# A change to a kernel

A Trainium2 kernel in raw Bass. Each change is traced through the code before it is run; then its result is given, and at the end why.

## The inputs

From the reference program:

~~~python
D_MODEL = 1024
BATCH = 1
SEQ = 1024
DEPTH = 1
DEC_BATCH = 8
DEC_SEQ = 1
PAST_LEN = 8192
PAGE_SIZE = 128
N_META = 16
RMS_EPS = 1e-6
MLA_HEADS = 16
Q_LORA = 384
KV_LORA = 256
NOPE_DIM = 64
ROPE_DIM = 32
V_DIM = D_MODEL // MLA_HEADS
ROPE_THETA = 10000.0
Q_BLOCK = 128
MLA_SCALE = (NOPE_DIM + ROPE_DIM) ** -0.5
NEG_BIG = -1e30
GDN_HEADS = 8
GDN_DK = 128
GDN_DV = D_MODEL // GDN_HEADS
GDN_KEY = GDN_HEADS * GDN_DK
GDN_VAL = GDN_HEADS * GDN_DV
GDN_QKV = 2 * GDN_KEY + GDN_VAL
CONV_W = 4
CHUNK = 64
N_GROUPS = 4
EXPERTS_PER_GROUP = 8
N_EXPERTS = N_GROUPS * EXPERTS_PER_GROUP
TOP_K = 2
D_EXPERT = 256
MOE_BLOCK = 128
OFF_KV = Q_LORA
OFF_QKV = OFF_KV + KV_LORA + ROPE_DIM
OFF_Z = OFF_QKV + GDN_QKV
OFF_B = OFF_Z + GDN_VAL
OFF_A = OFF_B + GDN_HEADS
OFF_GM = OFF_A + GDN_HEADS
OFF_GG = OFF_GM + D_MODEL
D_IN = OFF_GG + D_MODEL
IN_SPLITS = [OFF_KV, OFF_QKV, OFF_Z, OFF_B, OFF_A, OFF_GM, OFF_GG]
kernel_name = 'hybrid_mla_gdn_hmoe_step'
~~~

The reference program's inputs, by name, type and shape:

~~~text
x_prompt: float32 [1, 1024, 1024]
x_sample: float32 [8, 1, 1024]
cache_kv_latent: float32 [1, 640, 128, 256]
cache_k_rope: float32 [1, 640, 128, 32]
page_table: int32 [8, 64]
state_conv: float32 [1, 8, 3, 3072]
state_gdn: float32 [1, 8, 8, 128, 128]
meta_tokens: float32 [16, 1024]
norm_mix: float32 [1, 1024]
w_in: float32 [1, 1024, 6832]
q_norm: float32 [1, 384]
w_uq: float32 [1, 384, 16, 96]
kv_norm: float32 [1, 256]
w_uk: float32 [1, 256, 16, 64]
w_uv: float32 [1, 256, 16, 64]
conv_w: float32 [1, 4, 3072]
a_log: float32 [1, 8]
dt_bias: float32 [1, 8]
gdn_norm: float32 [1, 128]
w_out: float32 [1, 1024, 1024]
norm_ffn: float32 [1, 1024]
w_group: float32 [1, 1024, 4]
b_group: float32 [1, 4]
w_router: float32 [1, 1024, 32]
b_router: float32 [1, 32]
w_gate: float32 [1, 32, 1024, 256]
w_up: float32 [1, 32, 1024, 256]
w_down: float32 [1, 32, 256, 1024]
norm_final: float32 [1024]
~~~

## The kernel

This version passes the check below. Parts that the changes do not touch are left out, as marked.

~~~python
from contextlib import ExitStack
import concourse.bass as bass
from concourse import mybir
F32 = mybir.dt.float32
I32 = mybir.dt.int32
F32R = mybir.dt.float32r
BF16 = mybir.dt.bfloat16
ALU = mybir.AluOpType
ACT = mybir.ActivationFunctionType
AX_X = mybir.AxisListType.X
P = 128
D = 1024
KD = D // P
NS = 8
META = 16
SEQ = 1024
PROMPT = META + SEQ
ROWS = NS + PROMPT
HEAD_ROWS = NS + META
NT = 1 + SEQ // P
TILES = [(0, HEAD_ROWS)] + [(HEAD_ROWS + P * i, P) for i in range(NT - 1)]
CHUNKS = [(NS, META)] + TILES[1:]
EPS = 1e-6
HEADS = 16
QL = 384
KQ = QL // P
CL = 256
NOPE = 64
ROPE = 32
HALF = ROPE // 2
QK = NOPE + ROPE
# ... lines 32 to 44 left out
EXPERTS = GROUPS * PER_GROUP
DE = 256
BLOCKS = (2 * ROWS + EXPERTS * (P - 1) + P - 1) // P
SLOTS = BLOCKS * P
BANK = 512
# ... lines 50 to 64 left out
    def sb(self, name, shape, dt=F32):
        return self.stack.enter_context(self.nc.sbuf_tensor(name, shape, dt))
    def ps(self, name, shape):
        return self.stack.enter_context(self.nc.psum_tensor(name, shape, F32))
    def sem(self, name):
        self.sems.append(self.nc.alloc_semaphore(name=name))
        return self.sems[-1]
# ... lines 72 to 77 left out
def chained(eng, sem):
    count = [0]
    def link(ins):
        count[0] += 1
        ins.then_inc(sem, 1)
        eng.wait_ge(sem, count[0])
# ... lines 84 to 88 left out
        last = nc.tensor.matmul(out, lhs[a], rhs[b], start=(start and i == 0), stop=(stop and i == 2))
    return last
def load_constants(k):
# ... lines 92 to 98 left out
    with k.scope() as s:
        rows = s.sb("vec_rows", [P, P])
# ... lines 101 to 103 left out
        with nc.Block() as block:
            @block.sync
            def _(sp):
# ... lines 107 to 109 left out
                sp.dma_start(rows[V_CONV:V_MIX, :], d["conv_w"].rearrange("a w (j p) -> (a w j) p", p=P)).then_inc(c_loaded, 16)
                sp.dma_start(rows[V_MIX:V_Q, :], d["norm_mix"].rearrange("a (j p) -> (a j) p", p=P)).then_inc(c_loaded, 16)
                sp.dma_start(rows[V_Q:V_GDN, :], d["q_norm"].rearrange("a (j p) -> (a j) p", p=P)).then_inc(c_loaded, 16)
                sp.dma_start(rows[V_GDN:V_GDN + 1, :], d["gdn_norm"]).then_inc(c_loaded, 16)
            @block.vector
            def _(dve):
# ... lines 116 to 118 left out
                nc.vector.memset(rows[:], 0.0).then_inc(c_zero, 1)
# ... lines 120 to 122 left out
            def _(pe):
                pe.wait_ge(c_loaded, 6 * 16)
                nc.tensor.transpose(turned[:], rows[:], k.ident[:]).then_inc(c_turned, 1)
def normalise_input(k):
    nc, d = k.nc, k.dram
    with k.scope() as s:
# ... lines 129 to 135 left out
        zeroed, masked, hi_kept, lo_made = (s.sem(f"na_{n}") for n in ("zeroed", "masked", "hi_kept", "lo_made"))
        squared, meaned, inverted, rooted, scaled, turn_done, kept = (s.sem(f"na_{n}") for n in (
            "squared", "meaned", "inverted", "rooted", "scaled", "turned", "kept"))
        with nc.Block() as block:
            @block.sync
            def _(sp):
                for t, (r0, n) in enumerate(TILES):
# ... lines 143 to 145 left out
                    if t == 0:
                        sp.dma_start(x[0:NS, 0, :], d["x_sample"].rearrange("b t d -> (b t) d")).then_inc(loaded[0], 16)
                        sp.dma_start(x[NS:HEAD_ROWS, 0, :], d["meta_tokens"]).then_inc(loaded[0], 16)
# ... lines 149 to 151 left out
            def _(pool):
                nc.gpsimd.memset(k.qd[:, 0, :], 0.0)
                nc.gpsimd.memset(k.kvd[:, 0, :], 0.0).then_inc(zeroed, 1)
            @block.scalar
            def _(act):
# ... lines 157 to 160 left out
                def keep_hi(t):
                    r0, n = TILES[t]
                    act.wait_ge(masked, t + 1)
                    nc.scalar.copy(k.hT_hi[:, :, r0:r0 + n], m[:, :, 0:n]).then_inc(hi_kept, 1)
# ... lines 165 to 175 left out
            def _(dve):
# ... lines 177 to 189 left out
                for t, (r0, n) in enumerate(TILES):
                    dve.wait_ge(squared, t + 1)
                    nc.vector.tensor_scalar(mean[0:n, t:t + 1], ss[0:n, t:t + 1], 1.0 / D, EPS,
                                            ALU.mult, ALU.add).then_inc(meaned, 1)
# ... lines 194 to 213 left out
def project_input(k):
    nc, d = k.nc, k.dram
    w_in = d["w_in"][0].rearrange("(c p) n -> p c n", p=P)
    projT = d["projT"].rearrange("(g c) p t -> g p c t", c=4)
    with k.scope() as s:
# ... lines 219 to 229 stand in the diff
                (OFF_BA, 2 * GH, [(r0, n, t) for t, (r0, n) in enumerate(CHUNKS)] + [(0, NS, NT)],
                 lambda n, t: k.ba[0:n, t, :])]
        token_units = sum(len(j[2]) for j in jobs)
        assert token_units % 2 == 0
        J = len(jobs)
        runs = [(OFF_QKV, 0, 2, ACT.Copy), (OFF_QKV + 2 * BANK, 2, 4, ACT.Copy), (OFF_QKV + 6 * BANK, 6, 2, ACT.Silu), (OFF_G, 8, 4, ACT.Sigmoid)]
        with nc.Block() as block:
            @block.sync
            def _(sp):
                def load(before, c0, n, first):
                    for x in range(4):
                        if not first or x >= 2:
                            sp.wait_ge(w_split, before * 4 + (x - 1))
                        sp.dma_start(piece[:, x % 2, :, 0:n], w_in[:, 2 * x:2 * x + 2, bass.ds(c0, n)]).then_inc(piece_loaded[x % 2], 16)
                for i, (c0, n, tiles, _) in enumerate(jobs):
                    load(i, c0, n, i == 0)
# ... lines 246 to 250 left out
            def _(pe):
# ... lines 252 to 262 left out
                for _, g0, ng, _ in runs:
                    with pe.Fori(0, ng // 2) as i:
                        for h in range(2):
                            slot = (J + h) % 2
# ... lines 267 to 276 left out
            def _(dve):
                def split_weights(slot, n, before):
                    for x in range(4):
# ... lines 280 to 286 left out
                        nc.vector.tensor_tensor(w_lo[:, slot, 2 * x:2 * x + 2, 0:n], mine, m[:, :, 0:n], ALU.subtract).then_inc(w_split, 1)
# ... lines 288 to 297 left out
            def _(act):
                unit = 0
                for i, (c0, n, tiles, to) in enumerate(jobs):
                    for r0, m, t in tiles:
                        act.wait_ge(acc_ready, unit + 1)
                        nc.scalar.activation(to(m, t), acc[0:m, unit % 2, 0, 0:n], ACT.Copy).then_inc(acc_kept, 1)
                        unit += 1
                for _, g0, ng, func in runs:
                    with act.Fori(0, ng // 2) as i:
                        for h in range(2):
                            if g0:
                                act.wait_ge(stored[h], i * 16 + 16 * (g0 // 2))
                            for c4 in range(4):
                                u = 4 * (g0 + h) + c4
                                act.wait_ge(acc_ready, i * 8 + (token_units + u + 1))
                                for b, (a0, a1) in enumerate(SPANS):
                                    last = nc.scalar.activation(out[:, h, c4, a0:a1], acc[:, u % 2, b, 0:a1 - a0], func)
# ... lines 315 to 323 stand in the diff
                            pool.wait_ge(acc_kept, i * 8 + (token_units + 4 * (g0 + h) + 4))
                            pool.dma_start(projT[bass.ds(i * 2 + (g0 + h), 1)].rearrange("g p c t -> p (g c) t"),
                                           out[:, h]).then_inc(stored[h], 16)
# ... lines 327 to 332 stand in the diff
        state_rows = s.sb("cv_state_rows", [3 * NS, 3 * D])
        stateT = s.sb("cv_stateT", [P, GC, 3 * NS])
        x = s.sb("cv_x", [P, 4, ROWS])
        y = s.sb("cv_y", [P, 4, ROWS])
        tail = s.sb("cv_tail", [NS, 3 * D])
        tail_p = s.sb("cv_tail_p", [3, 3 * D])
        norm = s.sb("cv_norm", [P, 4, ROWS])
        tail_ps = s.ps("cv_tail_ps", [NS, 2, BANK])
        sum_ps = s.ps("cv_sum_ps", [P, 2, 3, BANK])
# ... lines 342 to 354 left out
        with nc.Block() as block:
# ... lines 356 to 369 left out
            def _(dve):
# ... lines 371 to 380 left out
                for j in range(GC):
# ... lines 382 to 386 left out
                    for i in range(3):
# ... lines 388 to 391 left out
                        nc.vector.scalar_tensor_tensor(out=yj[:, 0:NS], in0=earlier(j, 2 - i), scalar=w(j, 2 - i),
                                                       in1=yj[:, 0:NS], op0=ALU.mult, op1=ALU.add).then_inc(
# ... lines 394 to 421 left out
            def _(pe):
# ... lines 423 to 438 left out
                for j in range(GC):
# ... lines 440 to 443 left out
                    nc.tensor.transpose(tail_ps[0:3, j % 2, P:2 * P], x[:, j % 4, ROWS - 3:], k.ident[:]).then_inc(tail_turned, 1)
                    if j in BATCH:
                        sums(BATCH[j])
def gdn_gates(k):
    nc, d = k.nc, k.dram
    NB = NT + 1
    with k.scope() as s:
# ... lines 451 to 456 left out
        loaded, step, acted = s.sem("gg_loaded"), s.sem("gg_step"), s.sem("gg_acted")
        sums = s.sem("gg_sums")
        sums_kept, diffed = s.sem("gg_sums_kept"), s.sem("gg_diffed")
        with nc.Block() as block:
# ... lines 461 to 494 left out
            def _(pe):
# ... lines 496 to 499 left out
                nc.tensor.matmul(t_ps[:, 0, :], k.ones[0:META, :], k.g[0:META, 0, :], start=True, stop=True).then_inc(sums, 1)
def gdn_prompt(k):
    nc, d = k.nc, k.dram
    with k.scope() as s:
        levels = s.sb("gp_levels", [P, 7, P])
        S = s.sb("gp_state", [P, GH, DK])
# ... lines 506 to 509 left out
        consts, zeroed = s.sem("gp_consts"), s.sem("gp_zeroed")
# ... lines 511 to 527 left out
        with nc.Block() as block:
# ... lines 529 to 541 left out
            def _(pe):
# ... lines 543 to 547 left out
                for c in range(NT):
# ... lines 549 to 581 left out
                    for l in range(1, LV[c]):
# ... lines 583 to 598 left out
                        if l == 2:
# ... lines 600 to 602 left out
                            else:
                                pe.wait_ge(zeroed, 1)
# ... lines 605 to 625 left out
            def _(dve):
                nc.vector.memset(S[:], 0.0).then_inc(zeroed, 1)
                dve.wait_ge(consts, 16)
                for c in range(NT):
# ... lines 630 to 647 left out
                    nc.vector.tensor_tensor(ktok[0:n], ps[0][0:n], k.left[0:n, c, :].unsqueeze(2).to_broadcast([n, GH, P]), ALU.mult).then_inc(ktok_kept, 1)
# ... lines 649 to 655 left out
                    for l in range(1, LV[c]):
# ... lines 657 to 663 left out
                        if l == 2:
# ... lines 665 to 668 left out
                            nc.vector.tensor_tensor(r[0:n], r[0:n], k.beta[0:n, c, :].unsqueeze(2).to_broadcast([n, GH, P]), ALU.mult).then_inc(r_ready, 1)
# ... lines 670 to 672 left out
                    nc.vector.tensor_tensor(S[:], decayed[:], ps[2][:], ALU.add).then_inc(S_ready, 1)
            @block.gpsimd
            def _(pool):
                pool.wait_ge(consts, 16)
                pool.wait_ge(zeroed, 1)
                for c in range(NT):
                    sl, n = cols(c)
                    pool.wait_ge(local, 4 * c + 4)
                    for l in range(LV[c]):
# ... lines 682 to 686 left out
                        nc.gpsimd.tensor_tensor(B[0:n, :, 0:n], LT[0:n, :, 0:n],
                                                levels[0:n, l, 0:n].unsqueeze(1).to_broadcast([n, GH, n]), ALU.mult).then_inc(masked, 1)
                        if l == 1:
                            pool.wait_ge(exps, 2 * c + 1)
                            for i, to in ((GH, kg), (0, qg)):
                                nc.gpsimd.tensor_tensor(to[:, :, 0:n], k.convT[:, i:i + GH, sl], row_exp[:, :, 0:n], ALU.mult).then_inc(scaled_k, 1)
                        if l == 2:
                            if c:
                                pool.wait_ge(S_ready, c)
                            nc.gpsimd.tensor_tensor(decayed[:], S[:], k.total_exp[:, c, :].unsqueeze(2).to_broadcast([P, GH, DK]), ALU.mult).then_inc(S_decayed, 1)
# ... lines 697 to 718 left out
def gdn_sample(k):
# ... lines 720 to 722 left out
    with k.scope() as s:
        S = k.sample_state
# ... lines 725 to 734 left out
        rows = s.ps("gs_rows", [pairs, 2, P])
        upd = s.ps("gs_upd", [P, 2, 4, P])
        loaded, stored = s.sem("gs_loaded"), s.sem("gs_stored")
        pe_step, step, scaled, owned, updated, added = (s.sem(f"gs_{n}") for n in ("pe_step", "step", "scaled", "owned", "updated", "added"))
        with nc.Block() as block:
# ... lines 740 to 749 left out
            def _(pe):
# ... lines 751 to 753 left out
                nc.tensor.transpose(rows[:, 0, :], kq[:, 0], k.ident[:]).then_inc(pe_step, 1)
# ... lines 755 to 759 left out
                nc.tensor.transpose(rows[:, 1, :], delta[:], k.ident[:]).then_inc(pe_step, 1)
# ... lines 761 to 766 left out
            def _(pool):
                pool.wait_ge(step, 2)
                pool.wait_ge(pe_step, 2)
                for h in range(GH):
                    nc.gpsimd.tensor_tensor(S[:, :, h, :], S[:, :, h, :], gb[:, 0, h, :].unsqueeze(2).to_broadcast([P, NS, DK]), ALU.mult).then_inc(scaled, 1)
            @block.vector
            def _(dve):
# ... lines 774 to 792 left out
                V.tensor_tensor(oT[:], qs[:], t[:], ALU.add).then_inc(step, 1)
                dve.wait_ge(pe_step, 3)
                V.tensor_copy(drow[:], rows[:, 1, :]).then_inc(step, 1)
                dve.wait_ge(step, 7)
                def pick(g):
                    if g >= 2:
                        dve.wait_ge(updated, g - 1)
                    V.tensor_tensor(own[:, g % 2], drow[:].unsqueeze(1).to_broadcast([pairs, 4, P]),
                                    k.ident[0:pairs, 4 * g:4 * g + 4].unsqueeze(2).to_broadcast([pairs, 4, P]), ALU.mult).then_inc(owned, 1)
                pick(0)
                for g in range(N4):
# ... lines 804 to 809 left out
                    V.tensor_tensor(mine, mine, upd[:, g % 2], ALU.add).then_inc(added, 1)
# ... lines 811 to 816 left out
        squared, summed, logged, rooted, step, done = (s.sem(f"ge_{n}") for n in ("squared", "summed", "logged", "rooted", "step", "done"))
# ... lines 818 to 875 left out
def mla_latents(k):
    nc, d = k.nc, k.dram
    with k.scope() as s:
# ... lines 879 to 886 left out
        loaded, step, acted, turn_done, turn_kept = (s.sem(f"ml_{n}") for n in ("loaded", "step", "acted", "turned", "kept"))
        stored = s.sem("ml_stored")
        with nc.Block() as block:
            @block.sync
            def _(sp):
# ... lines 892 to 896 left out
                for c in range(KQ):
                    sp.dma_start(k.wuq[:, c, :, 0:QK], d["w_uq"][0, c * P:(c + 1) * P]).then_inc(k.w_loaded, 16)
                sp.dma_start(k.wuk[:], d["w_uk"][0].rearrange("(c p) h n -> p c (h n)", p=P)).then_inc(k.w_loaded, 16)
                sp.dma_start(k.turns_of[NOPE:P, :], d["c_ropeT"]).then_inc(k.w_loaded, 16)
                sp.wait_ge(step, 7)
                lat, ro = kvd[:, :, 0:CL], pad[:, :, NOPE:QK]
                for name, src, w in (("latent", lat, CL), ("rope", ro, ROPE)):
                    op, os = d[f"new_{name}_prompt"][0, 0], d[f"new_{name}_sample"][0, :, 0, :]
                    sp.dma_start(os, src[0:NS, 0, :]).then_inc(stored, 16)
                    sp.dma_start(op[0:META], src[NS:HEAD_ROWS, 0, :]).then_inc(stored, 16)
                    sp.dma_start(op[META:].rearrange("(t p) c -> p t c", p=P), src[:, 1:, :]).then_inc(stored, 16)
                sp.wait_ge(stored, 16 * 6)
            @block.vector
            def _(dve):
# ... lines 911 to 915 left out
                cos, sin = rope[:, :, 0:HALF], rope[:, :, HALF:ROPE]
# ... lines 917 to 932 left out
                for t, (r0, n) in enumerate(TILES):
# ... lines 934 to 937 left out
                    nc.vector.tensor_tensor(k.qlT[:, :, r0:r0 + n], bank[:, 1, 0:KQ * P].rearrange("p (c r) -> p c r", c=KQ)[:, :, 0:n],
                                            k.vecT[:, V_Q:V_GDN].unsqueeze(2).to_broadcast([P, KQ, n]), ALU.mult).then_inc(turn_kept, 1)
            @block.scalar
            def _(act):
                act.wait_ge(step, 1)
                act.wait_ge(loaded, 64)
                at = 0
                for t, (r0, n) in enumerate(TILES):
                    for i, (src, w) in enumerate(((kvd, CL), (qd, QL))):
                        if at:
                            act.wait_ge(acted, at)
# ... lines 949 to 953 left out
            def _(pe):
                pe.wait_ge(step, 7)
                for t, (r0, n) in enumerate(TILES):
# ... lines 957 to 961 left out
                    nc.tensor.transpose(bank[0:QK, 0, 2 * P:2 * P + n], pad[0:n, t, :], eye)
                    for c in range(KQ):
                        last = nc.tensor.transpose(bank[:, 1, c * P:c * P + n], qd[0:n, t, c * P:(c + 1) * P], eye)
                    last.then_inc(turn_done, 1)
def attend_prompt(k):
    nc, d = k.nc, k.dram
    PAIRS = HEADS // 2
    PER = 2 * NT
# ... lines 970 to 999 stand in the diff
            hp, i = divmod(u, PER)
            t, a = divmod(i, 2)
            n = CHUNKS[t][1]
            kl = META + P * t
            base = 0 if a == 0 else 3 * BANK - max(0, kl - 2 * BANK)
            return hp, t, a, n, kl, base
        groups, first = [], []
        for u in range(U):
# ... lines 1008 to 1011 left out
        def keys(j):
            return (0, META) if j == 0 else (META + P * (j - 1), P)
        def pieces(a, b):
            while a < b:
                e = min(b, (a // BANK + 1) * BANK)
                yield a, e
                a = e
# ... lines 1019 to 1026 stand in the diff
                def load(hp):
                    sp.dma_start(gm[:, hp % 2, NS:], d["projT"][GM0 + hp, :, NS:]).then_inc(pair_loaded[hp % 2], 16)
                    sp.dma_start(mix[:, hp % 2, NS:], d["mixT"][hp, :, NS:]).then_inc(pair_loaded[hp % 2], 16)
                sp.dma_start(future32[:], d["c_future"]).then_inc(loaded, 16)
                load(0)
                load(1)
                for hp in range(PAIRS):
                    sp.wait_ge(mixed, NT * (hp + 1))
                    sp.dma_start(d["mixT"][hp, :, NS:], mix[:, hp % 2, NS:]).then_inc(pair_stored[hp % 2], 16)
                    if hp + 2 < PAIRS:
                        sp.wait_ge(pair_stored[hp % 2], 16 * (hp // 2 + 1))
                        load(hp + 2)
                for i in range(2):
                    sp.wait_ge(pair_stored[i], 16 * PAIRS // 2)
            @block.gpsimd
# ... lines 1042 to 1060 stand in the diff
                    mixes[0] += 1
                    pool.wait_ge(gated, w + 1)
                    pool.wait_ge(roped, turns[0])
                    mine = mix[:, hp % 2, r0:r0 + n]
                    nc.gpsimd.tensor_tensor(mine, mine, og[:, w % 2, 0:n], ALU.add).then_inc(mixed, 1)
                for i in range(4):
# ... lines 1067 to 1077 stand in the diff
                    if u >= 5 and u % 2 == 1:
                        mix_in((u - 5) // 2)
# ... lines 1080 to 1102 stand in the diff
                                nc.tensor.matmul(mid[:, a * HEAD_ROWS:(a + 1) * HEAD_ROWS], k.wuq[:, c, 2 * hp + a, :], k.qlT[:, c, 0:HEAD_ROWS],
                                                 start=(c == 0), stop=(c == KQ - 1))
                        for c in range(2):
                            last = nc.tensor.matmul(mid[:, 2 * HEAD_ROWS:2 * HEAD_ROWS + META], k.wuk[:, c, hp * P:(hp + 1) * P], k.latT[:, c, NS:HEAD_ROWS],
                                                    start=(c == 0), stop=(c == 1))
                    last.then_inc(mid_made, 1)
                def make_values(j):
# ... lines 1110 to 1113 left out
                    for b in range(2):
                        for c in range(2):
                            last = nc.tensor.matmul(sc[0:n, 3 * (j % 2) + b, :], k.latT[:, c, r0:r0 + n], k.wuv[:, c, b * BANK:(b + 1) * BANK],
                                                    start=(c == 0), stop=(c == 1))
                    last.then_inc(v_made, 1)
                def scores(u, middle):
                    hp, t, a, n, kl, base = shape(u)
                    r0, slot = CHUNKS[t][0], 2 * (hp % 2) + a
# ... lines 1122 to 1128 stand in the diff
                            last = nc.tensor.matmul(scf[0:n, x:e], eye[0:n, 0:n], future[0:n, x - m0:e - m0], start=False, stop=True, skip_group_check=True)
                    return last
                def has_middle(u):
                    return shape(u)[4] > 2 * BANK
# ... lines 1133 to 1142 left out
                def values(w):
                    hp, t = divmod(w, NT)
# ... lines 1145 to 1148 left out
                    for j in range(t + 1):
                        kn = keys(j)[1]
                        for a in range(2):
                            h = 2 * hp + a
                            last = nc.tensor.matmul(op[a * NOPE:(a + 1) * NOPE, 0:n], val[0:kn, j, h * NOPE:(h + 1) * NOPE],
# ... lines 1154 to 1157 left out
                for j in range(NT):
                    make_values(j)
                    if j < STEPS:
                        make(0, j)
                pe.wait_ge(v_kept_a, NT)
                pe.wait_ge(v_kept_v, NT)
# ... lines 1164 to 1217 stand in the diff
                    dve.wait_ge(scored, u + 1)
                    nc.vector.reduce_max(mx[0:n, i:i + 1], scf[0:n, base:base + kl], AX_X).then_inc(maxed, 1)
                    dve.wait_ge(maxed, u + 1)
                    nc.vector.tensor_scalar(nm[0:n, i:i + 1], mx[0:n, i:i + 1], -MLA_SCALE, None, ALU.mult).then_inc(negated, 1)
                def normalise(u):
                    hp, t, a, n, kl, base = shape(u)
# ... lines 1224 to 1228 left out
                def gate(w):
                    hp, t = divmod(w, NT)
# ... lines 1231 to 1240 left out
                for j in range(NT):
                    n = CHUNKS[j][1]
                    dve.wait_ge(v_made, j + 1)
                    nc.vector.tensor_copy(val[0:n, j, 0:BANK], sc[0:n, 3 * (j % 2), :]).then_inc(v_kept_v, 1)
                    if j < STEPS:
                        take(0, j)
                for u in range(U + 4):
                    if u >= 5 and u % 2 == 1:
                        gate((u - 5) // 2)
                    if 1 <= u <= U:
                        normalise(u - 1)
                    if u < U:
                        softmax_max(u)
                        if step_of(u):
                            take(*step_of(u))
# ... lines 1256 to 1275 stand in the diff
                    for g in range(first[u], first[u + 1]):
                        x0, x1 = groups[g][1:]
                        act.wait_ge(p_turned, g + 1)
                        if w >= 2 and g == first[u]:
                            act.wait_ge(valued, w - 1)
                        if x0 == 0:
                            last = nc.scalar.copy(pT[0:META, w % 2, a, 0, 0:n], tp[0:META, g % 2, 0, 0:n])
                        lo = max(x0, 1)
                        if x1 > lo:
                            last = nc.scalar.copy(pT[:, w % 2, a, lo:x1, 0:n], tp[:, g % 2, lo - x0:x1 - x0, 0:n])
                        last.then_inc(pT_kept, 1)
                act.wait_ge(k.w_loaded, 16 * 6)
                w = k.wuq[:].rearrange("p c h n -> p (c h) n")
                nc.scalar.copy(w[:, :, QK:QK + HALF], w[:, :, NOPE + HALF:QK])
                nc.scalar.copy(w[:, :, QK + HALF:P], w[:, :, NOPE:NOPE + HALF]).then_inc(swapped, 1)
                for j in range(NT):
                    n = CHUNKS[j][1]
                    act.wait_ge(v_made, j + 1)
                    nc.scalar.copy(val[0:n, j, BANK:], sc[0:n, 3 * (j % 2) + 1, :]).then_inc(v_kept_a, 1)
                    if j < STEPS:
                        take(0, j)
                for u in range(U + 2):
                    if u >= 2:
                        keep_turned(u - 2)
                    if u < U:
                        hp, t, a, n, kl, base = shape(u)
# ... lines 1302 to 1309 left out
def attend_sample(k):
    nc, d = k.nc, k.dram
    R = 8
    G = PAGES * PAGE // (P * R)
    STEPS = 2 * G
    W = HEADS
    with k.scope() as s:
# ... lines 1317 to 1329 left out
        wuk = spare[:, 0:2 * HEADS * NOPE].rearrange("p (c n) -> p c n", c=2)
# ... lines 1331 to 1343 left out
        sc = s.ps("as_s", [P, 2, BANK])
        pp = s.ps("as_pp", [P, R, P])
        vp = s.ps("as_v", [P, BANK])
        scf = sc[:].rearrange("p a n -> p (a n)")
# ... lines 1348 to 1357 left out
        with nc.Block() as block:
            @block.sync
            def _(sp):
                sp.dma_start(table[:], d["page_table"].rearrange("b n -> (b n)").partition_broadcast(P)).then_inc(placed, 16)
                sp.dma_start(place[:], d["c_place"]).then_inc(placed, 16)
                sp.dma_start(wuk, d["w_uk"][0].rearrange("(c p) h n -> p c (h n)", p=P)).then_inc(loaded, 16)
# ... lines 1364 to 1371 left out
            def _(pool):
# ... lines 1373 to 1379 left out
                for t in range(STEPS):
# ... lines 1381 to 1389 left out
                    for b4 in range(4):
                        b = 4 * (t % 2) + b4
                        at = bass.IndirectOffsetOnAxis(ap=rows_of[:, t // 2, b:b + 1], axis=0)
                        nc.gpsimd.indirect_dma_start(out=lat[:, t % 3, b4, :], out_offset=None, in_=lat_rows, in_offset=at).then_inc(pages[t % 3], 16)
                        nc.gpsimd.indirect_dma_start(out=rop[:, t % 3, b4, :], out_offset=None, in_=rop_rows, in_offset=at).then_inc(pages[t % 3], 16)
                regroup(STEPS - 1)
            def chunk_kept(eng, g):
                half, c = divmod(g, 9)
                if c % 2 == 0:
                    eng.wait_ge(kept_a, 5 * half + c // 2 + 1)
                else:
                    eng.wait_ge(kept_v, 4 * half + c // 2 + 1)
            @block.tensor
            def _(pe):
# ... lines 1404 to 1417 left out
                nc.tensor.transpose(vp[0:ROPE, 272:272 + NS], k.new_row[:, CL:CK], k.ident[0:NS, 0:NS]).then_inc(set_pe, 1)
# ... lines 1419 to 1437 left out
                def score(t, half):
                    q = t % 2
                    pe.wait_ge(kept_a, 10 * t + 5 * half + 5)
                    pe.wait_ge(kept_v, 8 * t + 4 * half + 4)
# ... lines 1442 to 1502 left out
            def _(dve):
# ... lines 1504 to 1507 left out
                for i in range(4):
                    rows = slice(32 * i, 32 * i + 32)
# ... lines 1510 to 1512 left out
                for i in range(4):
                    rows = slice(32 * i, 32 * i + 32)
# ... lines 1515 to 1517 left out
                nc.vector.tensor_scalar(rows_of[:], gap[:], float(PAGE // R), place[:, 1:2], ALU.mult, ALU.add).then_inc(rows_made, 1)
# ... lines 1519 to 1521 left out
                for u in range(8):
                    dve.wait_ge(set_pe, u + 1)
                    nc.vector.tensor_copy(wukT[:, 2 * u:2 * u + 2, :], tp[0:NOPE, u % 2, :].rearrange("p (h c) -> p h c", h=2)).then_inc(setup, 1)
# ... lines 1525 to 1531 left out
                def keep(t, half):
                    for c in range(1, 9, 2):
                        g = 18 * t + 9 * half + c
                        dve.wait_ge(turned, g + 1)
                        if t:
                            dve.wait_ge(scored, 2 * (t - 1) + half + 1)
                        nc.vector.tensor_copy(cT[:, half, c, :], tp[:, g % 3, :]).then_inc(kept_v, 1)
# ... lines 1539 to 1548 left out
                def collect(t):
                    q, x = t % 2, (t // 2) % 2
                    dve.wait_ge(pv_done, t + 1)
                    nc.vector.scalar_tensor_tensor(out=acc[:, q, :], in0=acc[:, q, :], scalar=corr[:, q, x:x + 1], in1=vp[:, 0:CL],
                                                   op0=ALU.mult, op1=ALU.add).then_inc(acc_kept, 1)
                for t in range(STEPS):
# ... lines 1555 to 1561 left out
                    nc.vector.reduce_max(mh[:, 0:1], sc[:, 0, :], AX_X).then_inc(halfmax, 1)
# ... lines 1563 to 1565 left out
                    nc.vector.reduce_max(mh[:, 1:2], sc[:, 1, :], AX_X).then_inc(halfmax, 1)
# ... lines 1567 to 1580 left out
                dve.wait_ge(acc_kept, STEPS)
# ... lines 1582 to 1603 left out
            def _(act):
                def keep(t, half):
                    for c in range(0, 9, 2):
                        g = 18 * t + 9 * half + c
                        act.wait_ge(turned, g + 1)
                        if t:
                            act.wait_ge(scored, 2 * (t - 1) + half + 1)
                        nc.scalar.copy(cT[:, half, c, :], tp[:, g % 3, :]).then_inc(kept_a, 1)
                def keep_p(t):
# ... lines 1613 to 1615 left out
                    nc.scalar.copy(pT[:, 0:4, :], pp[:, 0:4, :]).then_inc(p_kept_a, 1)
                for t in range(STEPS):
# ... lines 1618 to 1626 left out
                    nc.scalar.activation(pr[:], scf, ACT.Exp, bias=nm[:, q, x:x + 1], scale=MLA_SCALE, accum_out=rs[:, q, x:x + 1]).then_inc(expd, 1)
# ... lines 1628 to 1632 left out
def project_output(k):
    nc, d = k.nc, k.dram
    NL = GROUPS + EXPERTS
    with k.scope() as s:
# ... lines 1637 to 1655 left out
        with nc.Block() as block:
            @block.sync
            def _(sp):
# ... lines 1659 to 1667 left out
                def load_mix(i):
                    a, e = MIX_PARTS[i]
                    rows = slice(TILES[a][0], TILES[e - 1][0] + TILES[e - 1][1])
# ... lines 1671 to 1781 left out
def route(k):
    nc, d = k.nc, k.dram
    with k.scope() as s:
        before = s.sb("ro_before", [P, P])
# ... lines 1786 to 1788 left out
        zero = s.sb("ro_zero", [P, BLOCKS], I32)
# ... lines 1790 to 1793 left out
        base = s.sb("ro_base", [P, NT + 1, EXPERTS])
# ... lines 1795 to 1801 left out
        loaded, step, acted, summed = s.sem("ro_loaded"), s.sem("ro_step"), s.sem("ro_acted"), s.sem("ro_summed")
        exps_asked, weights_asked, counted, placed = (s.sem(f"ro_{n}") for n in ("exps_asked", "weights_asked", "counted", "placed"))
        cleared, zeroed, scattered = s.sem("ro_cleared"), s.sem("ro_zeroed"), s.sem("ro_scattered")
# ... lines 1805 to 1899 left out
def experts(k):
# ... lines 1901 to 1905 left out
    with k.scope() as s:
# ... lines 1907 to 1929 left out
        def turns(eng, body):
# ... lines 1931 to 2065 left out
def combine(k):
    nc, d = k.nc, k.dram
    with k.scope() as s:
# ... lines 2069 to 2075 left out
        half, added, squared, meaned, inverted, rooted, normed = (s.sem(f"co_{n}") for n in (
# ... lines 2077 to 2153 left out
        k.q0T = k.sb("q0T", [QK, HEADS, NS])
        k.new_row = k.sb("new_row", [NS, CK])
        with k.scope() as s:
            k.latT = s.sb("latT", [P, 2, ROWS])
            k.qlT = s.sb("qlT", [P, KQ, ROWS])
            k.ropeT = s.sb("ropeT", [QK, ROWS])
            k.turns_of = s.sb("turns_of", [P, ROWS])
            k.wuq = s.sb("wuq", [P, KQ, HEADS, P])
            k.wuk = s.sb("wuk", [P, 2, HEADS * NOPE])
# ... lines 2163 to 2171 left out
        k.turns = k.sb("turns", [1, 1], I32)
# ... lines 2173 to 2199 left out
    for t, (r0, n) in enumerate(TILES):
# ... lines 2201 to 2238 left out
~~~

## The check

Each version is built for the chip and then run in the instruction-level simulator with its race detector on. The run must end, and the outputs must be finite and agree with the reference within bounds. A version can fail by a data race, a semaphore race, a deadlock, NaN or inf, wrong values, a read of memory that it has not written, or a refusal by the build. The simulator fills memory that was never written with NaN and refuses most reads of bytes that still belong to an earlier tile.

## Change 1, to the kernel above

~~~diff
--- before.py
+++ after.py
@@ -219,11 +219,13 @@
         w_hi, w_lo = (s.sb(f"pi_w_{n}", [P, 2, KD, BANK], F32R) for n in ("hi", "lo"))
         piece, m = s.sb("pi_piece", [P, 2, 2, BANK]), s.sb("pi_m", [P, 2, BANK])
         out = s.sb("pi_out", [P, 2, 4, ROWS])
+        zero = s.sb("pi_zero", [P, P])
         acc = s.ps("pi_acc", [P, 2, 3, BANK])
         piece_loaded = [s.sem(f"pi_piece_loaded{i}") for i in range(2)]
         acc_ready, acc_kept = s.sem("pi_acc_ready"), s.sem("pi_acc_kept")
         stored = [s.sem(f"pi_stored{i}") for i in range(2)]
         latents_out, masked, w_split = s.sem("pi_latents_out"), s.sem("pi_masked"), s.sem("pi_w_split")
+        zero_made, zeroed = s.sem("pi_zero_made"), s.sem("pi_zeroed")
         whole = [(r0, n, t) for t, (r0, n) in enumerate(TILES)]
         jobs = [(0, QL, whole, lambda n, t: k.qd[0:n, t, :]),
                 (QL, CK, whole, lambda n, t: k.kvd[0:n, t, :]),
@@ -315,9 +317,14 @@
                                 last.then_inc(acc_kept, 1)
             @block.gpsimd
             def _(pool):
+                nc.gpsimd.memset(zero[:], 0.0).then_inc(zero_made, 1)
                 pool.wait_ge(acc_kept, 2 * NT)
                 pool.dma_start(d["latents"][:, :, 0:QL], k.qd[:]).then_inc(latents_out, 16)
                 pool.dma_start(d["latents"][:, :, QL:], k.kvd[:]).then_inc(latents_out, 16)
+                pool.wait_ge(zero_made, 1)
+                with pool.Fori(2 * ROWS // P, BLOCKS) as b:
+                    pool.dma_start(d["expert_out"][bass.ds(b * P, P), :].rearrange("p (x n) -> p x n", n=P),
+                                   zero[:].unsqueeze(1).to_broadcast([P, D // P, P])).then_inc(zeroed, 16)
                 for _, g0, ng, _ in runs:
                     with pool.Fori(0, ng // 2) as i:
                         for h in range(2):
@@ -327,6 +334,7 @@
                 for h in range(2):
                     pool.wait_ge(stored[h], 16 * 6)
                 pool.wait_ge(latents_out, 32)
+                pool.wait_ge(zeroed, 16 * (BLOCKS - 2 * ROWS // P))
 def convolve(k):
     nc, d = k.nc, k.dram
     with k.scope() as s:
@@ -970,30 +978,28 @@
     U = PAIRS * PER
     W = PAIRS * NT
     STEPS = 7
-    STEP_AT = {2: 0, 3: 1, 4: 2, 5: 3, 6: 4, 8: 5, 10: 6}
+    STEP_AT = {2: 0, 3: 1, 4: 2, 5: 3, 6: 4, 7: 5, 8: 6}
+    STEP_BANK = (2, 1, 4, 2, 1, 4, 2)
     HALVES = [(HEAD_ROWS, HEAD_ROWS + BANK), (HEAD_ROWS + BANK, ROWS)]
     with k.scope() as s:
         val = s.sb("at_val", [P, NT, D])
-        qT = s.sb("at_qT", [QK, 4, ROWS])
+        qT = s.sb("at_qT", [P, 4, ROWS])
         keyT = s.sb("at_keyT", [QK, 4, PROMPT])
         future32, future, eye = s.sb("at_future32", [P, P]), s.sb("at_future", [P, P], BF16), s.sb("at_eye", [P, P], BF16)
         gm, mix = s.sb("at_gm", [P, 2, ROWS]), s.sb("at_mix", [P, 2, ROWS])
         p = s.sb("at_p", [P, 3, PROMPT])
         pT = s.sb("at_pT", [P, 2, 2, NT, P])
         og = s.sb("at_og", [P, 2, P])
-        tc, ts = (s.sb(f"at_{n}", [P, 2, BANK]) for n in ("tc", "ts"))
-        zero = s.sb("at_zero", [P, P])
+        tc, ts = (s.sb(f"at_{n}", [QK, BANK]) for n in ("tc", "ts"))
         mx, nm, l, il = (s.sb(f"at_{n}", [P, 2]) for n in ("mx", "nm", "l", "il"))
         sc = s.ps("at_sc", [P, 5, BANK])
         scf = sc[:].rearrange("p b n -> p (b n)")
-        mid = sc[:, 2, :]
         tp = s.ps("at_tp", [P, 2, 4, P])
         op = s.ps("at_op", [P, BANK])
         loaded, eyes, swapped, spread = (s.sem(f"at_{n}") for n in ("loaded", "eyes", "swapped", "spread"))
         pair_loaded, pair_stored = ([s.sem(f"at_{n}{i}") for i in range(2)] for n in ("pair_loaded", "pair_stored"))
         v_made, v_kept_a, v_kept_v = (s.sem(f"at_{n}") for n in ("v_made", "v_kept_a", "v_kept_v"))
-        mid_made, mid_kept_a, mid_kept_v, roped = (s.sem(f"at_{n}") for n in ("mid_made", "mid_kept_a", "mid_kept_v", "roped"))
-        zero_made, zeroed = s.sem("at_zero_made"), s.sem("at_zeroed")
+        mid_made, mid_kept_a, mid_kept_v, half_roped, roped = (s.sem(f"at_{n}") for n in ("mid_made", "mid_kept_a", "mid_kept_v", "half_roped", "roped"))
         scored, maxed, negated, expd, inverted, normed = (s.sem(f"at_{n}") for n in ("scored", "maxed", "negated", "expd", "inverted", "normed"))
         p_turned, pT_kept, valued, gated, mixed = (s.sem(f"at_{n}") for n in ("p_turned", "pT_kept", "valued", "gated", "mixed"))
         def shape(u):
@@ -1019,8 +1025,12 @@
         def step_of(u):
             hp, i = divmod(u, PER)
             return (hp + 1, STEP_AT[i]) if i in STEP_AT and hp + 1 < PAIRS else None
-        def rope_step(hp, step):
-            return 5 * hp + (step if step < 4 else 4)
+        def mid_of(hp, step):
+            return sc[:, STEP_BANK[step] if hp else 2, :]
+        def wait_kept(eng, hp, step):
+            eng.wait_ge(mid_kept_a, STEPS * hp + step + 1)
+            if hp or step > 3:
+                eng.wait_ge(mid_kept_v, 2 * hp + min(2, max(0, step - 3)))
         with nc.Block() as block:
             @block.sync
             def _(sp):
@@ -1042,19 +1052,28 @@
             def _(pool):
                 mixes, turns = [0], [0]
                 def turn_rope(hp, step):
-                    r = rope_step(hp, step)
-                    turns[0] += 1
+                    slot = 2 * (hp % 2)
+                    pool.wait_ge(mid_kept_a, STEPS * hp + step + 1)
                     if mixes[0]:
                         pool.wait_ge(mixed, mixes[0])
-                    pool.wait_ge(mid_kept_v, STEPS * hp + step + 1)
+                    if turns[0]:
+                        pool.wait_ge(roped, turns[0])
                     if step < 4:
-                        a, half = divmod(step, 2)
-                        c0, c1 = HALVES[half]
-                        nc.gpsimd.tensor_tensor(qT[NOPE:QK, 2 * (hp % 2) + a, c0:c1], tc[NOPE:QK, r % 2, 0:c1 - c0], ts[NOPE:QK, r % 2, 0:c1 - c0], ALU.add).then_inc(roped, 1)
+                        c0, c1 = HALVES[step % 2]
+                        x, y = (qT[rows, slot + step // 2, c0:c1] for rows in (slice(NOPE, QK), slice(QK, P)))
+                        cos, sin = k.turns_of[NOPE:QK, c0:c1], k.turns_of[QK:P, c0:c1]
+                        z, zs = (v[NOPE:QK, :] for v in (tc, ts))
                     else:
-                        x, y = (v[NOPE:QK, r % 2, 0:2 * HEAD_ROWS].rearrange("p (a r) -> p a r", a=2) for v in (tc, ts))
-                        nc.gpsimd.tensor_tensor(k.q0T[NOPE:QK, 2 * hp:2 * hp + 2, :], x[:, :, 0:NS], y[:, :, 0:NS], ALU.add)
-                        nc.gpsimd.tensor_tensor(qT[NOPE:QK, 2 * (hp % 2):2 * (hp % 2) + 2, 0:HEAD_ROWS], x, y, ALU.add).then_inc(roped, 1)
+                        x, y = (qT[rows, slot:slot + 2, 0:HEAD_ROWS] for rows in (slice(NOPE, QK), slice(QK, P)))
+                        cos, sin = (k.turns_of[rows, 0:HEAD_ROWS].unsqueeze(1).to_broadcast([ROPE, 2, HEAD_ROWS]) for rows in (slice(NOPE, QK), slice(QK, P)))
+                        z, zs = (v[NOPE:QK, 0:2 * HEAD_ROWS].rearrange("p (a r) -> p a r", a=2) for v in (tc, ts))
+                    nc.gpsimd.tensor_tensor(z, x, cos, ALU.mult).then_inc(half_roped, 1)
+                    nc.gpsimd.tensor_tensor(zs, y, sin, ALU.mult).then_inc(half_roped, 1)
+                    turns[0] += 1
+                    pool.wait_ge(half_roped, 2 * turns[0])
+                    if step == 6:
+                        nc.gpsimd.tensor_tensor(k.q0T[NOPE:QK, 2 * hp:2 * hp + 2, :], z[:, :, 0:NS], zs[:, :, 0:NS], ALU.add)
+                    nc.gpsimd.tensor_tensor(x, z, zs, ALU.add).then_inc(roped, 1)
                 def mix_in(w):
                     hp, t = divmod(w, NT)
                     r0, n = CHUNKS[t]
@@ -1067,11 +1086,6 @@
                     last = nc.gpsimd.tensor_copy(keyT[NOPE:QK, i, :], k.ropeT[NOPE:QK, NS:])
                 last.then_inc(spread, 1)
                 pool.wait_ge(spread, 1)
-                nc.gpsimd.memset(zero[:], 0.0).then_inc(zero_made, 1)
-                pool.wait_ge(zero_made, 1)
-                with pool.Fori(2 * ROWS // P, BLOCKS) as b:
-                    pool.dma_start(d["expert_out"][bass.ds(b * P, P), :].rearrange("p (x n) -> p x n", n=P),
-                                   zero[:].unsqueeze(1).to_broadcast([P, D // P, P])).then_inc(zeroed, 16)
                 for step in (0, 1, 2, 3, 6):
                     turn_rope(0, step)
                 for u in range(U + 4):
@@ -1080,23 +1094,26 @@
                     step = step_of(u) if u < U else None
                     if step and step[1] not in (4, 5):
                         turn_rope(*step)
-                pool.wait_ge(zeroed, 16 * (BLOCKS - 2 * ROWS // P))
             @block.tensor
             def _(pe):
                 def make(hp, step):
-                    at = STEPS * hp + step
-                    if at:
-                        pe.wait_ge(mid_kept_a, at)
-                        pe.wait_ge(mid_kept_v, at)
+                    mid = mid_of(hp, step)
+                    if hp and step >= 3:
+                        wait_kept(pe, hp, step - 3)
+                    elif step:
+                        if hp == 0:
+                            wait_kept(pe, hp, step - 1)
+                    elif hp:
+                        wait_kept(pe, hp - 1, STEPS - 1)
                     if step < 4:
                         a, half = divmod(step, 2)
                         c0, c1 = HALVES[half]
                         for c in range(KQ):
-                            last = nc.tensor.matmul(mid[:], k.wuq[:, c, 2 * hp + a, :], k.qlT[:, c, c0:c1], start=(c == 0), stop=(c == KQ - 1))
+                            last = nc.tensor.matmul(mid, k.wuq[:, c, 2 * hp + a, :], k.qlT[:, c, c0:c1], start=(c == 0), stop=(c == KQ - 1))
                     elif step < 6:
                         c0, c1 = HALVES[step - 4]
                         for c in range(2):
-                            last = nc.tensor.matmul(mid[:], k.wuk[:, c, hp * P:(hp + 1) * P], k.latT[:, c, c0:c1], start=(c == 0), stop=(c == 1))
+                            last = nc.tensor.matmul(mid, k.wuk[:, c, hp * P:(hp + 1) * P], k.latT[:, c, c0:c1], start=(c == 0), stop=(c == 1))
                     else:
                         for a in range(2):
                             for c in range(KQ):
@@ -1122,7 +1139,7 @@
                     for x, e in pieces(base, base + kl):
                         if (x // BANK == 2) != middle:
                             continue
-                        last = nc.tensor.matmul(scf[0:n, x:e], qT[:, slot, r0:r0 + n], keyT[:, slot, x - base:e - base], start=True, stop=False, skip_group_check=True)
+                        last = nc.tensor.matmul(scf[0:n, x:e], qT[0:QK, slot, r0:r0 + n], keyT[:, slot, x - base:e - base], start=True, stop=False, skip_group_check=True)
                     m0 = base + kl - n
                     for x, e in pieces(m0, m0 + n):
                         if (x // BANK == 2) == middle:
@@ -1164,54 +1181,38 @@
                 pe.wait_ge(spread, 1)
                 pe.wait_ge(eyes, 1)
                 for u in range(U + 3):
+                    if u < U and step_of(u):
+                        make(*step_of(u))
                     if 2 <= u < U + 2:
                         turn(u - 2)
                     if u < U:
                         hp, t, a = shape(u)[0:3]
                         if t == 0 and a == 0:
-                            pe.wait_ge(mid_kept_a, STEPS * (hp + 1))
-                            pe.wait_ge(mid_kept_v, STEPS * (hp + 1))
+                            wait_kept(pe, hp, STEPS - 1)
                             pe.wait_ge(roped, 5 * (hp + 1))
+                        if t == 4 and hp + 1 < PAIRS:
+                            wait_kept(pe, hp + 1, 4 + a)
                         if u >= 2:
                             pe.wait_ge(expd, u - 1)
                         last = scores(u, False)
                         if not has_middle(u):
                             last.then_inc(scored, 1)
-                        if step_of(u):
-                            make(*step_of(u))
                     if u >= 4 and u % 2 == 0:
                         values((u - 4) // 2)
                     if u < U and has_middle(u):
                         pe.wait_ge(expd, u)
                         if hp + 1 < PAIRS:
-                            pe.wait_ge(mid_kept_a, STEPS * (hp + 2))
-                            pe.wait_ge(mid_kept_v, STEPS * (hp + 2))
+                            wait_kept(pe, hp + 1, STEPS - 1)
                         scores(u, True).then_inc(scored, 1)
             @block.vector
             def _(dve):
                 def take(hp, step):
-                    at = STEPS * hp + step
-                    dve.wait_ge(mid_made, at + 1)
-                    slot = 2 * (hp % 2)
-                    if step < 4:
-                        r = rope_step(hp, step)
-                        c0, c1 = HALVES[step % 2]
-                        if r >= 2:
-                            dve.wait_ge(roped, r - 1)
-                        nc.vector.tensor_tensor(tc[NOPE:QK, r % 2, :], mid[NOPE:QK, :], k.turns_of[NOPE:QK, c0:c1], ALU.mult)
-                        nc.vector.tensor_tensor(ts[NOPE:QK, r % 2, :], mid[QK:P, :], k.turns_of[QK:P, c0:c1], ALU.mult).then_inc(mid_kept_v, 1)
-                    elif step < 6:
-                        c0, c1 = HALVES[step - 4]
-                        nc.vector.tensor_copy(keyT[0:NOPE, slot + 1, c0 - NS:c1 - NS], mid[NOPE:P, :]).then_inc(mid_kept_v, 1)
-                    else:
-                        r = rope_step(hp, step)
-                        if r >= 2:
-                            dve.wait_ge(roped, r - 1)
-                        for to, rows in ((tc, slice(NOPE, QK)), (ts, slice(QK, P))):
-                            nc.vector.tensor_tensor(to[NOPE:QK, r % 2, 0:2 * HEAD_ROWS].rearrange("p (a r) -> p a r", a=2),
-                                                    mid[rows, 0:2 * HEAD_ROWS].rearrange("p (a r) -> p a r", a=2),
-                                                    k.turns_of[rows, 0:HEAD_ROWS].unsqueeze(1).to_broadcast([ROPE, 2, HEAD_ROWS]), ALU.mult)
-                        nc.vector.tensor_copy(keyT[0:NOPE, slot + 1, 0:META], mid[NOPE:P, 2 * HEAD_ROWS:2 * HEAD_ROWS + META]).then_inc(mid_kept_v, 1)
+                    if step not in (4, 5):
+                        return
+                    mid = mid_of(hp, step)
+                    c0, c1 = HALVES[step - 4]
+                    dve.wait_ge(mid_made, STEPS * hp + step + 1)
+                    nc.vector.tensor_copy(keyT[0:NOPE, 2 * (hp % 2) + 1, c0 - NS:c1 - NS], mid[NOPE:P, :]).then_inc(mid_kept_v, 1)
                 def softmax_max(u):
                     hp, t, a, n, kl, base = shape(u)
                     i = u % 2
@@ -1256,20 +1257,21 @@
             @block.scalar
             def _(act):
                 def take(hp, step):
-                    at = STEPS * hp + step
-                    act.wait_ge(mid_made, at + 1)
+                    mid = mid_of(hp, step)
+                    act.wait_ge(mid_made, STEPS * hp + step + 1)
                     slot = 2 * (hp % 2)
                     if step < 4:
                         c0, c1 = HALVES[step % 2]
-                        nc.scalar.copy(qT[0:NOPE, slot + step // 2, c0:c1], mid[0:NOPE, :]).then_inc(mid_kept_a, 1)
+                        nc.scalar.copy(qT[:, slot + step // 2, c0:c1], mid).then_inc(mid_kept_a, 1)
                     elif step < 6:
                         c0, c1 = HALVES[step - 4]
                         nc.scalar.copy(keyT[0:NOPE, slot, c0 - NS:c1 - NS], mid[0:NOPE, :]).then_inc(mid_kept_a, 1)
                     else:
-                        q = mid[0:NOPE, 0:2 * HEAD_ROWS].rearrange("p (a r) -> p a r", a=2)
-                        nc.scalar.copy(qT[0:NOPE, slot:slot + 2, 0:HEAD_ROWS], q)
-                        nc.scalar.copy(k.q0T[0:NOPE, 2 * hp:2 * hp + 2, :], q[:, :, 0:NS])
-                        nc.scalar.copy(keyT[0:NOPE, slot, 0:META], mid[0:NOPE, 2 * HEAD_ROWS:2 * HEAD_ROWS + META]).then_inc(mid_kept_a, 1)
+                        q = mid[:, 0:2 * HEAD_ROWS].rearrange("p (a r) -> p a r", a=2)
+                        nc.scalar.copy(k.q0T[0:NOPE, 2 * hp:2 * hp + 2, :], q[0:NOPE, :, 0:NS])
+                        for a in range(2):
+                            nc.scalar.copy(keyT[0:NOPE, slot + a, 0:META], mid[a * NOPE:(a + 1) * NOPE, 2 * HEAD_ROWS:2 * HEAD_ROWS + META])
+                        nc.scalar.copy(qT[:, slot:slot + 2, 0:HEAD_ROWS], q).then_inc(mid_kept_a, 1)
                 def keep_turned(u):
                     n = shape(u)[3]
                     w, a = divmod(u, 2)
~~~

### Trace

1. The hunks in order.
 - `project_input` set-up: `pi_zero` [P, P] (512 B per partition) and semaphores `zero_made`, `zeroed`.
 - `project_input` pool: memset of `zero`, a Fori of zero stores to `expert_out`, and a final wait on `zeroed`.
 - `attend_prompt` set-up: new `STEP_AT`, new `STEP_BANK`, `qT` with 128 partitions, `tc`/`ts` [QK, BANK] single-buffered; `mid` and the local zero buffer go; `half_roped` is added.
 - Helpers: `mid_of` and `wait_kept` replace `rope_step`.
 - Pool `turn_rope`: takes over the multiplies, reading `qT` in SBUF.
 - Pool: the zero stores and their wait leave.
 - PE `make`: banks 2, 1, 4 of `sc` and new waits; `scores` reads `qT[0:QK]`.
 - PE loop: `make` moves to the front; a wait appears at `t == 4`.
 - DVE `take`: only steps 4 and 5 remain.
 - ACT `take`: copies all 128 partitions and both key halves of META.

2. Zero stores. ROWS is 1048 and `2 * ROWS // P` is 16. GROUPS * PER_GROUP is 32, so BLOCKS is (2096 + 4064 + 127) // 128 = 49. The Fori gives 33 DMAs, and the last wait asks 16 * (49 - 16) = 528, which is 33 * 16. The memset is ordered by `pool.wait_ge(zero_made, 1)`. Only the total of `zeroed` is waited for, so overlapping completions do no harm. `zero` is not freed before that wait. The stores touch `expert_out` only; the stores in the same block go to `latents` and `projT`. The final wait ends them in the block, ahead of routing and the experts.

3. Space in `project_input`. The visible scope is 65536 (w_hi, w_lo) + 8192 + 4096 + 33536 + 512 = 111872 B. The persistent buffers are largely in lines left out, so the total cannot be formed; growth is 512 B. In attention `tc` and `ts` shrink, the zero buffer leaves, and `qT` keeps its bytes per partition.

4. Which banks do the scores use? For a=0 the base is 0, for a=1 it is 1536 while kl ≤ 1024. At t=3, kl=400: banks 0 and 3. At t=4, kl=528: banks 0-1 and 3-4. At t=8, kl=1040: a=0 covers 0..1040 (banks 0, 1, 2) and a=1 covers 1520..2560 (banks 2, 3, 4).

5. Steps inside a pair, by i = u % 18: i=2 bank 2, i=3 bank 1, i=4 bank 4, i=5 bank 2, i=6 bank 1, i=7 bank 4, i=8 bank 2. Banks 1 and 4 are free of scores for i ≤ 7. At i=8 `wait_kept(pe, hp + 1, 4)` comes before scores into bank 1; at i=9 the wait for step 5 comes before bank 4. Bank 2 is used by scores only at i=16 and 17, after `wait_kept(pe, hp + 1, STEPS - 1)`.

6. Can `make` at the front overwrite the previous pair's last scores? Step 0 runs at i=2 before that trip's `expd` wait. The trip at i=1 has waited `expd` ≥ u-1 with its own u, which covers units through u-2, the previous pair's i=17. That exp follows `negated`, hence `maxed`, so both readers are finished. Steps 1 and 2 come later still. For hp+1=1, the value banks 0, 1, 3, 4 are covered by the `v_kept_a` and `v_kept_v` waits ahead of the loop.

7. Mid against mid. With hp ≥ 1, step 3 waits for step 0 (bank 2), 4 for 1 (bank 1), 5 for 2 (bank 4), 6 for 3 (bank 2). Step 0 waits for the previous pair's step 6. Steps 1 and 2 have no wait of their own; the previous pair's steps 4 and 5 were waited for at its `t == 4` trips. For hp=0 every step is in bank 2 and waits for step-1.
 `wait_kept` counts: step 3 asks DVE for 2*hp, step 4 for +1, steps 5 and 6 for +2. DVE increments once at step 4 and once at 5, so these match. For hp=0, step 5 asks a ≥ 5, v ≥ 1 and step 6 asks a ≥ 6, v ≥ 2.

8. Same-bank reads by two engines. In steps 4 and 5 ACT reads partitions 0-63 and DVE 64-127. The Trainium skill's PSUM page measures different quadrants of one bank as clean. In steps 0-3 and 6 ACT is the only reader.

9. `turn_rope`. Pool waits `mid_kept_a` ≥ STEPS*hp + step + 1, so the copy into `qT[:, slot + step // 2, c0:c1]` has landed. Both multiplies increment `half_roped`, and `2 * turns[0]` is waited for after turns grows: 2, 4, up to 80 over 40 turns. The add writes x, which the first multiply read; that wait closes it. The next turn's overwrite of `tc`/`ts` waits `roped` ≥ turns[0]. At step 6 the `q0T` add has no increment, but the following add does. Could that following increment outrun the first add? The GPSIMD page says consecutive Pool instructions are no barrier between Q7 cores, yet an instruction completes only when all eight cores are done, and each core takes its work in turn. This closes the overwrite of `z`.

10. Operands. x and cos start at partition 64, y and sin at 96, so the two inputs of each multiply share a start; `zs` is written at 64 from inputs at 96. Does Pool accept that shift? The Trainium skill does not say for Pool with input and output starts apart; every start is a multiple of 32 and no PSUM is touched, so the known prohibition on GpSimd in PSUM is met. The possible stale read between Q7 cores is covered, since every read of `tc`/`ts` is behind a semaphore. Shapes: 32 x 512, or 32 x 2 x 24, all alike. `turns_of[64:128]` is loaded by a DMA counted in `w_loaded`; ACT waits 16*6 before its first take, and Pool follows through `mid_kept_a`.

11. Reuse of `qT` slots. ACT writes pair hp+1's slot, last read by pair hp-1. The copy waits `mid_made`, whose matmul PE issued behind pair hp-1's scores; MATMULs complete in program order. Pool's reads of the upper rows in hp-1 ended before `roped` 5*hp, which PE also waited for. Rows 96-127 are kept out of the product by `qT[0:QK, ...]`. The roped rows are ready through `pe.wait_ge(roped, 5 * (hp + 1))`; the steps turned per pair are 0, 1, 2, 3, 6, five in all.

12. `keyT` META columns. ACT writes slot and slot+1 from mid rows 0-63 and 64-127, the old DVE copy's contents. Both precede the increment on its last copy. `q0T` gets its 64 lower rows from ACT and rows 64-95 from Pool, as `z + zs`.

13. Deadlock. At i=8 PE needs ACT's and DVE's takes from i=6. DVE's loop takes in the trip of the same u. ACT's take in that loop is in lines left out; its prologue pairs steps with `make(0, j)`. With the take in trip u, ACT at i=6 needs PE's i=6 scores and turns, already issued. The same distance holds for i=9 and i=7. Pool's turn at i=8 needs ACT's take, earlier mixes and its own earlier turns, while PE waits directly for it only in the next pair's first trip. No cycle appears.

14. Weighing. No fault was met. The riskiest new access is PE's write of scores into banks 1 and 4 after the spread-out mid steps, closed by `wait_kept(pe, hp + 1, 4 + a)`. The remaining doubts are the space total in `project_input` and Pool's partition shift. The forecast is that the version passes.

Verdict before the run: it passes the check (chance of passing: 85 in 100).

### Result

The version passed the check. It also gave the right result on a Trainium2 chip.

## Why change 1 passed

A near version failed with a data race:

~~~text
PsumBankConflict: PSUM bank conflict (core 0): Activation READ(at_sc) and the earlier DVE READ(at_sc) both use PSUM bank 2, partitions 64-95, and nothing orders them: the earlier instruction is DVE instruction #880 and engine Activation is only synchronized with DVE instructions through #878.
Prior Instruction I-13506 : DVE TensorCopy wait:S[at_mid_made]>=7 out=[dt.float32@at_keyT_set+1040:[[4160, 64], [1, 16]]] in=[dt.float32@at_sc_set+164912:[[2560, 64], [1, 16]]]  update:S[at_mid_kept_v]++1
Current Instruction I-14961 : ACT TensorCopy out=[dt.float32@at_qT_set:[[4192, 128], [1048, 2], [1, 24]]] in=[dt.float32@at_sc_set+1024:[[2560, 128], [1, 48]]]  update:S[at_mid_kept_a]++1
~~~

From that version to this one:

~~~diff
--- before.py
+++ after.py
@@ -1031,5 +1031,5 @@
             eng.wait_ge(mid_kept_a, STEPS * hp + step + 1)
             if hp or step > 3:
-                eng.wait_ge(mid_kept_v, 3 * hp + max(0, step - 3))
+                eng.wait_ge(mid_kept_v, 2 * hp + min(2, max(0, step - 3)))
         with nc.Block() as block:
             @block.sync
@@ -1208,14 +1208,10 @@
             def _(dve):
                 def take(hp, step):
-                    if step < 4:
+                    if step not in (4, 5):
                         return
                     mid = mid_of(hp, step)
+                    c0, c1 = HALVES[step - 4]
                     dve.wait_ge(mid_made, STEPS * hp + step + 1)
-                    slot = 2 * (hp % 2) + 1
-                    if step < 6:
-                        c0, c1 = HALVES[step - 4]
-                        nc.vector.tensor_copy(keyT[0:NOPE, slot, c0 - NS:c1 - NS], mid[NOPE:P, :]).then_inc(mid_kept_v, 1)
-                    else:
-                        nc.vector.tensor_copy(keyT[0:NOPE, slot, 0:META], mid[NOPE:P, 2 * HEAD_ROWS:2 * HEAD_ROWS + META]).then_inc(mid_kept_v, 1)
+                    nc.vector.tensor_copy(keyT[0:NOPE, 2 * (hp % 2) + 1, c0 - NS:c1 - NS], mid[NOPE:P, :]).then_inc(mid_kept_v, 1)
                 def softmax_max(u):
                     hp, t, a, n, kl, base = shape(u)
@@ -1274,5 +1270,6 @@
                         q = mid[:, 0:2 * HEAD_ROWS].rearrange("p (a r) -> p a r", a=2)
                         nc.scalar.copy(k.q0T[0:NOPE, 2 * hp:2 * hp + 2, :], q[0:NOPE, :, 0:NS])
-                        nc.scalar.copy(keyT[0:NOPE, slot, 0:META], mid[0:NOPE, 2 * HEAD_ROWS:2 * HEAD_ROWS + META])
+                        for a in range(2):
+                            nc.scalar.copy(keyT[0:NOPE, slot + a, 0:META], mid[a * NOPE:(a + 1) * NOPE, 2 * HEAD_ROWS:2 * HEAD_ROWS + META])
                         nc.scalar.copy(qT[:, slot:slot + 2, 0:HEAD_ROWS], q).then_inc(mid_kept_a, 1)
                 def keep_turned(u):
~~~

The easiest place to break is step 6 of the projection. It holds two heads' queries and the META key columns in PSUM bank 2, all 128 partitions. ACT now copies the whole height with `nc.scalar.copy(qT[:, slot:slot + 2, 0:HEAD_ROWS], q)`, so any DVE read of partitions 64-127 would share a quadrant with it.

The near version kept that DVE read: its `else` branch copied `mid[NOPE:P, 2 * HEAD_ROWS:2 * HEAD_ROWS + META]`. Both engines waited only for `mid_made`, and the message names this pair, I-13506 and I-14961, at bank 2, partitions 64-95. Different columns do not help: the PSUM page says two engines on one bank and quadrant collide, two reads included, and the message enforces the same.

Here `if step not in (4, 5): return` removes DVE from step 6, and ACT's `for a in range(2)` copies both key halves itself. DVE then increments twice per pair, which `2 * hp + min(2, max(0, step - 3))` counts. In steps 4 and 5 ACT reads partitions 0-63 and DVE 64-127, disjoint quadrants. The kernel before the change split step 6 the same way, with ACT reading only `mid[0:NOPE, ...]`.

The trace in hindsight. The forecast was right. Step 8 decided it: ACT alone reads in steps 0-3 and 6, and steps 4 and 5 use separate quadrants. Step 7 counted the matching DVE increments correctly, and step 12 found the moved key copy.

Step 7 is false in "were waited for at its `t == 4` trips": `wait_kept(pe, hp + 1, 4 + a)` stands in the trips of the pair before the one whose steps it covers. It is also false in "every step is in bank 2 and waits for step-1": for hp=0, step 0 waits for nothing.

Step 13 rested on ACT's take in left-out lines, and step 6 on left-out exp lines; the pass agrees with both. The result settles the space total of step 3 and the partition shift of step 10.

To carry over. When one engine's copy out of PSUM is widened to more partitions, check every other engine's read of that bank for a shared 32-partition quadrant, even at other columns, and recount the semaphore waits if a reader is removed.
